# A change to a kernel

A Trainium2 kernel in Tile for eight cores. Each change is traced through the code before it is run; then its result is given, and at the end why.

## The inputs

From the reference program:

~~~python
D_MODEL = 1024
BATCH = 1
SEQ = 1024
DEPTH = 1
HEAD_DIM = 64
HEADS_PER_GROUP = 8
DILATED_GROUPS = ((128, 1), (512, 4), (2048, 16))
N_ATTN_HEADS = HEADS_PER_GROUP * len(DILATED_GROUPS)
ATTN_QKV_WIDTH = N_ATTN_HEADS * HEAD_DIM
ATTN_OUT_WIDTH = HEADS_PER_GROUP * HEAD_DIM
N_FOURIER_GROUPS = 4
FOURIER_GROUP_DIM = 128
FOURIER_WIDTH = N_FOURIER_GROUPS * FOURIER_GROUP_DIM
D_FF = 4 * D_MODEL
NUM_BUCKETS = 32
REL_MAX_DISTANCE = 1024
Q_OFF = 0
K_OFF = Q_OFF + ATTN_QKV_WIDTH
V_OFF = K_OFF + ATTN_QKV_WIDTH
F_OFF = V_OFF + ATTN_QKV_WIDTH
GA_OFF = F_OFF + FOURIER_WIDTH
GF_OFF = GA_OFF + D_MODEL
IN_WIDTH = GF_OFF + D_MODEL
DEEPNORM_ALPHA = (2 * DEPTH) ** 0.25
DEEPNORM_BETA = (8 * DEPTH) ** -0.25
LN_EPS = 1e-5
NEG_INF = -1e30
kernel_name = "hybrid_fourier_dilated_attn_encoder"
_drawn_inputs = setup_float32
def setup_float32(seed: int = 0) -> dict:
    key = jax.random.key(0)
    ks = jax.random.split(key, 16)
    f32 = jnp.float32
    nrm = lambda k, shape, scale: jax.random.normal(k, shape, f32) * scale
    return {
        "x": nrm(ks[0], (BATCH, SEQ, D_MODEL), 1.0),
        "rel_bias": nrm(ks[1], (NUM_BUCKETS, N_ATTN_HEADS), 0.1),
        "w_in": nrm(ks[2], (DEPTH, D_MODEL, IN_WIDTH), D_MODEL ** -0.5),
        "w_fourier_out": nrm(ks[3], (DEPTH, FOURIER_WIDTH, D_MODEL), DEEPNORM_BETA * FOURIER_WIDTH ** -0.5),
        "w_attn_out": nrm(ks[4], (DEPTH, ATTN_OUT_WIDTH, D_MODEL), DEEPNORM_BETA * ATTN_OUT_WIDTH ** -0.5),
        "w_out": nrm(ks[5], (DEPTH, D_MODEL, D_MODEL), DEEPNORM_BETA * D_MODEL ** -0.5),
        "ln1_g": 1.0 + nrm(ks[6], (DEPTH, D_MODEL), 0.02),
        "ln1_b": nrm(ks[7], (DEPTH, D_MODEL), 0.02),
        "w_up": nrm(ks[8], (DEPTH, D_MODEL, D_FF), D_MODEL ** -0.5),
        "b_up": nrm(ks[9], (DEPTH, D_FF), 0.02),
        "w_down": nrm(ks[10], (DEPTH, D_FF, D_MODEL), DEEPNORM_BETA * D_FF ** -0.5),
        "b_down": nrm(ks[11], (DEPTH, D_MODEL), 0.02),
        "ln2_g": 1.0 + nrm(ks[12], (DEPTH, D_MODEL), 0.02),
        "ln2_b": nrm(ks[13], (DEPTH, D_MODEL), 0.02),
    }
def setup_float32(seed=0):
    import zlib
    import numpy as np
    out = dict(_drawn_inputs(seed))
    spreads = {}
    factors = {'rel_bias': 8.0,
     'w_attn_out': 3.436,
     'ln1_b': 2.766,
     'b_up': 4.658,
     'b_down': 3.946,
     'ln2_g': 2.889,
     'ln2_b': 2.747}
    for name, (base, spread) in spreads.items():
        noise = np.random.default_rng([zlib.crc32(name.encode()), seed]).standard_normal(out[name].shape)
        drawn = base * np.exp(spread * noise) if base else spread * noise
        out[name] = __import__('jax').numpy.asarray(drawn.astype(out[name].dtype))
    for name, factor in factors.items():
        out[name] = (out[name] * factor).astype(out[name].dtype)
    return out
def setup_inputs():
    return {k: jnp.asarray(v).astype(jnp.bfloat16) for k, v in setup_float32(0).items()}
~~~

## The kernel

This version passes the check below. Parts that the changes do not touch are left out, as marked.

~~~python
import math
import numpy as np
import ml_dtypes
import concourse.bass as bass
from concourse import mybir
from concourse.masks import make_identity
BF = mybir.dt.bfloat16
F32 = mybir.dt.float32
ACT = mybir.ActivationFunctionType
OP = mybir.AluOpType
GROUPS = [list(range(8))]
ALPHA = 2.0 ** 0.25
MIX = 0.5 / ALPHA
EPS = 1e-5
NEG = -1e30
W = 384
CORES = ("core_a", "core_b", "hbm")
def input_shard_spec():
    return {
        "x": (None, None, CORES),
        "w_fourier_out": (None, None, CORES),
        "w_attn_out": (None, None, CORES),
        "w_up": (None, None, CORES),
        "b_up": (None, CORES),
        "w_down": (None, CORES, None),
    }
def _buckets(rel):
    n = np.abs(rel)
    n_f = np.maximum(n, 1).astype(np.float32)
    large = 8 + (np.log(n_f / 8) / math.log(1024 / 8) * 8).astype(np.int32)
    large = np.minimum(large, 15)
    return (np.where(rel > 0, 16, 0) + np.where(n < 8, n, large)).astype(np.int32)
# ... lines 33 to 45 left out
def _chan_dft():
    ch = np.arange(64)[:, None]
    t = np.zeros((8, 64, 128), np.float64)
    for c in range(8):
        j = 2 * np.arange(64)[None, :] + c % 2
        a = 2 * np.pi * ((ch * j) % 128) / 128
        t[c, :, 0:64] = np.cos(a) * MIX / math.sqrt(128)
        t[c, :, 64:128] = np.sin(a) * MIX / math.sqrt(128)
    return t.reshape(8 * 64, 128).astype(ml_dtypes.bfloat16)
def _fold_sign():
    s = np.ones((8, 128), np.float32)
    s[1::2] = -1.0
    return s.reshape(1024, 1)
def _seq_dft():
    s = np.arange(512)
    a = 2 * np.pi * ((s[:, None] * s[None, :]) % 1024) / 1024
    t = np.stack([np.cos(a) / 32, np.sin(a) / 32], 0)
    return t.reshape(1024, 512).astype(ml_dtypes.bfloat16)
def _f32_consts():
    c = np.zeros((128, 198), np.float32)
    signs = ((1, -1, 1, -1), (1, 1, -1, -1), (1, -1, -1, 1))
    for n, o, at in ((32, 0, lambda b, t: 32 * b + t), (16, 131, lambda b, t: 4 * t + b)):
        for b in range(4):
            for t in range(n):
                for b2 in range(4):
                    c[at(b, t), o + at(b2, t)] = 0.25
                for j in range(3):
                    c[at(b, t), o + 4 * n + j] = signs[j][b]
    return c
def _tail_onehot():
    c = np.zeros((128, 6, 64), np.float32)
    for k in range(4):
        for p in range(128):
            c[p, k, 4 * (p % 16) + k] = 1.0
        for s in range(2):
            for u in range(16):
                c[32 * k + 16 * s + u, 4 + s, 4 * u + k] = 1.0
    return c.reshape(128, 384).astype(ml_dtypes.bfloat16)
def _red_onehot():
    c = np.zeros((128, 2, 32), np.float32)
    for s in range(2):
        for p in range(128):
            c[p, s, 16 * s + p % 16] = 1.0
    return c.reshape(128, 64).astype(ml_dtypes.bfloat16)
def _alt():
    r = np.where(np.arange(512) % 2 == 0, 1.0, -1.0) / 32
    return r.reshape(1, 512).astype(ml_dtypes.bfloat16)
def _weave(a, b):
    n, m = len(a), len(b)
    j = 0
    for i, f in enumerate(a):
        f()
        while j < m and (j + 1) * n <= (i + 1) * m:
            b[j]()
            j += 1
    for f in b[j:]:
        f()
def kernel(tc, ins, outs):
    with tc.manual_schedule():
        _kernel(tc, ins, outs)
def _kernel(tc, ins, outs):
# ... lines 107 to 117 left out
    with (
# ... lines 119 to 121 left out
        tc.tile_pool(name="dr", bufs=1, space=bass.MemoryType.DRAM) as dr,
        nc.allow_non_contiguous_dma(reason="small strided loads"),
        nc.allow_low_precision(reason="bf16 max"),
    ):
        def mm_tile(dt=F32, n=512):
            return ps.tile([128, n], dt, name="mm", tag="mm", bufs=3)
        def s_tile():
            return ps.tile([128, 512], F32, name="s", tag="s", bufs=3)
        def acc_tile():
            return ps.tile([128, 512], F32, name="acc", tag="acc", bufs=1)
        def sm_tile(shape, dt=F32):
            return ps.tile(shape, dt, name="sm", tag="sm", bufs=1)
        wz = sb.tile([128, 512], BF, name="wz")
        nc.vector.memset(wz[:], 0.0)
        def warm(n, w):
            pw = s_tile()
            for i in range(n):
                nc.tensor.matmul(pw[:, 0:w], wz[:, 0:128], wz[:, 0:w], start=True, stop=True, skip_group_check=True)
        warm(5, 512)
        w_in = ins["w_in"][0].rearrange("(k p) c -> p k c", p=128)
        tab = sb.tile([33, 3], BF, name="tab")
        nc.vector.memset(tab[32:33], 1.0)
        xk = sb.tile([128, 8, 128], BF, name="xk")
        nc.sync.dma_start(out=xk[:], in_=ins["x"][0].rearrange("(p t) d -> p t d", t=8))
        pid = nc.sync.partition_id()
        oh = sb.tile([33, 6 * W], BF, name="oh", tag="early2")
        flip = sb.tile([128, 128], BF, name="flip")
        nc.scalar.dma_start(out=oh[:], in_=oh_d[:, :])
        nc.scalar.dma_start(out=flip[:], in_=fl_d[:, :])
        wq = sb.tile([128, 8, 3, 128], BF, name="wq", tag="wqh", bufs=2)
        wv = sb.tile([128, 8, 3, 64], BF, name="wv", tag="wqh", bufs=2)
        def load_qk(g, c):
            o = 1536 * c + 512 * g
            nc.sync.dma_start(out=wq[:, :, g, 64 * c:64 * c + 64], in_=w_in[:, :, o:o + 512][:, :, bass.ds(pid * 64, 64)])
# ... lines 156 to 162 left out
        ident = sb.tile([128, 128], BF, name="ident")
        make_identity(nc, ident[:])
        V = sb.tile([128, 3, 8, 128], BF, name="V")
        nc.vector.memset(V[:, :, :, 64:128], 1.0)
        Q = sb.tile([65, 3, 1024], BF, name="Q")
        K = sb.tile([65, 3, 1024], BF, name="K", tag="kk")
        xm = sb.tile([128, 1024], BF, name="xm")
        xT = sb.tile([128, 8, 1024], BF, name="xT", tag="xt")
        big = sb.tile([128, 8, 1024], BF, name="bigr", tag="big")
        mTs = [sb.tile([128, 2, 8, 32], BF, name=f"mTall{h}") for h in range(2)]
        hTs = [sb.tile([128, 2, 8, 256], BF, name=f"hT{h}") for h in range(2)]
        cm = tc.collective(replica_groups=GROUPS, shared_outs=[xT[:], big[:], mTs[0][:], mTs[1][:], hTs[0][:]], sems=13)
        cc = cm.__enter__()
        def send(i, dst, src, cc=cc, **kw):
            inc = cc.remote_dma_broadcast_einops(dst, src, remote_sem=cc.sems[i], **kw)
            cc.wait_inc(cc.sems[i], inc, acquire=[dst])
        ag = dict(repeat="R p f -> S p R f")
        a2a = dict(rearrange="R p S t -> S p R t")
# ... lines 181 to 183 left out
        def evac_x(cp, a, b):
            cp(xm[:, a:b].rearrange("c (p t) -> c p t", t=8), px[:].rearrange("c (t p) -> c p t", t=8)[:, a // 8:b // 8, :])
# ... lines 186 to 195 left out
        mhalf = sb.tile([128, 2], F32, name="mhalf")
        nc.gpsimd.memset(mhalf[:], -0.5)
        mvs = [sb.tile([128, 6], F32, name=f"mv{i}") for i in range(9)]
        for mv in mvs:
            nc.gpsimd.memset(mv[:, 5:6], math.sqrt(EPS))
        for mv in mvs[0:4]:
            nc.gpsimd.memset(mv[:, 5:6], math.sqrt(EPS) / ALPHA)
        mvh = [sb.tile([128, 2, 6], BF, name=f"mvh{i}") for i in range(7)]
# ... lines 204 to 208 left out
        wf = sb.tile([128, 8, 128], BF, name="wf")
        sg = sb.tile([128, 1], F32, name="sg")
        cd = sb.tile([128, 128], BF, name="cd")
        u_sb = sb.tile([128, 1024], BF, name="u_sb")
        vT = sb.tile([128, 1024], BF, name="vT")
        ue = sb.tile([128, 512], BF, name="ue", tag="ue")
        uo = sb.tile([128, 512], BF, name="uo")
        al = sb.tile([128, 512], BF, name="al")
        z1 = sb.tile([128, 64], BF, name="z1")
        mneg = sb.tile([128, 128], BF, name="mneg")
        wg = sb.tile([128, 8, 2, 128], BF, name="wg")
        sd = sb.tile([128, 2, 4, 512], BF, name="sd", tag="sdd")
        wy = sb.tile([128, 8, 128], BF, name="wy")
        wo = sb.tile([128, 8, 1024], BF, name="wo")
        xo = sb.tile([128, 2, 8, 64], BF, name="xo")
        wu = sb.tile([128, 8, 512], BF, name="wu")
        wd = sb.tile([128, 4, 1024], BF, name="wd")
        def own_order(t, g, n):
            if g == 0:
                return t[:, 512 * n:512 * n + 512]
            m = 64 if g == 2 else 128
            return t.rearrange("c (r p) -> c p r", p=2 * m)[:, m * n:m * n + m, :]
        def by_class(t, g):
            return t if g == 0 else t.rearrange("c (p r) -> c p r", r=8 if g == 2 else 4)
        def evac_qk(n, g, p):
            cp = nc.vector.tensor_copy if g == 1 and n == 0 else nc.scalar.copy
            cp(own_order(Q[0:64, g, :], g, n), by_class(p[0:64, :], g))
            cp(own_order(K[0:64, g, :], g, n), by_class(p[64:128, :], g))
        def proj_qk(n, g):
            p = mm_tile()
            def mm(k):
                nc.tensor.matmul(p[:], wq[:, k, g, :], xT[:, k, n * 512:(n + 1) * 512], start=k == 0, stop=k == 7)
                if k == 7:
                    evac_qk(n, g, p)
            return [lambda k=k: mm(k) for k in range(8)]
        def toks(t, g, i):
            if g == 0:
                return t[:, 128 * i:128 * i + 128]
            if g == 1:
                s = 512 * (i // 4) + i % 4
                return t[:, s:s + 509:4]
            return t[:, i:i + 1017:8]
        mall = sb.tile([128, 24], F32, name="mall")
        def first_pass(g, i, dst):
# ... lines 253 to 258 left out
            elif g == 1:
# ... lines 260 to 263 left out
                n = 192
            else:
                kk, qq = K[0:65, 2, 128 * i:128 * i + 128], Q[0:65, 2, 128 * i:128 * i + 128]
                bias = BN[:, 2, 64:192]
                n = 128
            nc.tensor.matmul(dst[:, 0:n], qq, kk, start=True, stop=True, skip_group_check=True)
            c = g * 8 + i
            def reduce():
                junk = wk.tile([128, 256], BF, name="junk", tag="junk")
                nc.vector.tensor_tensor_reduce(junk[:, 0:n], dst[:, 0:n], bias, 1.0, NEG, OP.add, OP.max, mall[:, c:c + 1])
            return reduce
        def first_pass_pairs(g):
            def pair(i):
                st = s_tile()
                r0 = first_pass(g, i, st[:, 0:256])
                r1 = first_pass(g, i + 1, st[:, 256:512])
                r0()
                r1()
            return [lambda i=i: pair(i) for i in range(0, 8, 2)]
        def proj_v(g):
            p = mm_tile()
            def mm(i, k):
                nc.tensor.matmul(p[:, 64 * i:64 * i + 64], toks(xT[:, k, :], g, i), wv[:, k, g, :], start=k == 0, stop=k == 7, skip_group_check=True)
                if i == 7 and k == 7:
                    (nc.vector.tensor_copy if g else nc.scalar.copy)(V[:, g, :, 0:64], p[:].rearrange("p (i c) -> p i c", i=8))
            return [lambda i=i, k=k: mm(i, k) for i in range(8) for k in range(8)]
        def run(*lists):
            for l in lists:
                for f in l:
                    f()
        def proj_qk0(g, i, p):
            for k in range(8):
                nc.tensor.matmul(p[:, 256 * i:256 * i + 256], wq[:, k, g, :], xT[:, k, 256 * i:256 * i + 256], start=k == 0, stop=k == 7, skip_group_check=True)
            if i:
                evac_qk(0, g, p)
        vsb = sb.tile([1, 6, W], BF, name="vsb", tag="early")
        def bias_rows(a, b):
            for i in range(a, b):
                p = s_tile()
                nc.tensor.matmul(p[0:1, 0:W], tab[:, i % 3:i % 3 + 1], oh[:, i * W:(i + 1) * W], start=True, stop=True)
                if i % 2:
                    nc.scalar.activation(vsb[:, i, :], p[0:1, 0:W], ACT.Copy, scale=8.0)
                else:
                    nc.vector.tensor_scalar(vsb[:, i, :], p[0:1, 0:W], 8.0, None, OP.mult)
        warm(4, 512)
        pq = [mm_tile() for g in range(2)]
# ... lines 310 to 312 left out
        BT = sb.tile([128, 6, 256], BF, name="BT")
        va = vsb[:]
        for i in range(6):
            nc.gpsimd.dma_start(out=BT[:, i, :], in_=bass.AP(va.tensor, va.offset + W * i + 1, [list(va.ap[0]), [1, 128], [1, 256]]))
        nc.vector.memset(wv[0:1, 0, 0, 0:1], 0.0)
        nc.gpsimd.memset(Q[64:65], 0.0)
        nc.gpsimd.memset(cd[64:128], 0.0)
        for t in (ue, uo, u_sb, vT):
            nc.gpsimd.memset(t[64:128], 0.0)
        for t in (al, z1, mneg):
            nc.gpsimd.memset(t[:], 0.0)
        for g in range(3):
            o = 3072 + 512 * g
            nc.sync.dma_start(out=wv[:, :, g, :], in_=w_in[:, :, o:o + 512][:, :, bass.ds(pid * 64, 64)])
        nc.vector.memset(K[64:65], 1.0)
        proj_qk0(0, 1, pq[0])
# ... lines 329 to 331 left out
        nc.vector.memset(wf[0:1, 0, 0:1], 0.0)
        nc.sync.dma_start(out=wf[:], in_=w_in[:, :, 4608:5120][:, :, bass.ds((pid // 2) * 128, 128)])
        nc.sync.dma_start(out=sg[:], in_=sg_d[bass.ds(pid * 128, 128), :])
        nc.sync.dma_start(out=cd[0:64], in_=cd_d[bass.ds(pid * 64, 64), :])
        nc.sync.dma_start(out=al[0:1], in_=al_d[:, :])
        alc = sb.tile([128, 1], BF, name="alc")
        nc.sync.dma_start(out=alc[:], in_=al_d[0:1, 0:128].rearrange("o p -> p o"))
        for f in range(2):
            nc.sync.dma_start(out=sd[:, f], in_=sd_d[512 * f:512 * f + 512, :].rearrange("(t p) s -> p t s", p=128))
        for i in range(2):
            nc.sync.dma_start(out=wg[:, :, i, :], in_=w_in[:, :, 5120 + 1024 * i:6144 + 1024 * i][:, :, bass.ds(pid * 128, 128)])
        nc.sync.dma_start(out=wy[0:64], in_=ins["w_attn_out"][0].rearrange("(r e) c -> e r c", e=64))
        for i in range(2):
            nc.sync.dma_start(
                out=wy[64:128, i:8:2, :], in_=ins["w_fourier_out"][0].rearrange("(g m p) c -> m p g c", g=4, p=2)[:, i])
        def load_wo(i):
            nc.sync.dma_start(out=wo[:, 2 * i:2 * i + 2], in_=ins["w_out"][0, 256 * i:256 * i + 256].rearrange("(k p) c -> p k c", p=128))
        fc = sb.tile([128, 198], F32, name="fc")
        nc.sync.dma_start(out=fc[:], in_=fc_d[:, :])
        fch = sb.tile([128, 131], BF, name="fch")
        run(proj_qk(1, 0), proj_qk(1, 1))
        fp01 = fp0 + fp1
        BN = sb.tile([128, 3, 256], BF, name="BN")
        def unflip(a, b):
            p = s_tile()
            for j in range(a, b):
                nc.tensor.matmul(p[:, 256 * (j - a):256 * (j - a) + 256], flip[:], BT[:, j, :], start=True, stop=True, skip_group_check=True)
            nc.vector.tensor_copy(BN[:, a:b, :].rearrange("p g j -> p (g j)"), p[:, 0:256 * (b - a)])
        unflip(0, 2)
        unflip(2, 3)
        _weave(proj_qk(0, 2) + proj_qk(1, 2), fp01)
        pp = nc.gpsimd.partition_id()
        for h in range(2):
            nc.gpsimd.tensor_copy(xo[:, h], xT[:, :, 512 * h:512 * h + 512][:, :, bass.ds(pp * 64, 64)])
        w64 = sb.tile([128, 8, 64], BF, name="w64")
        nc.gpsimd.tensor_scalar(w64[:], wf[:, :, 64:128], sg[:, 0:1], None, OP.mult)
        nc.gpsimd.tensor_tensor(w64[:], w64[:], wf[:, :, 0:64], OP.add)
        def proj_u():
            p = mm_tile()
            def mm(k):
                for n in range(2):
                    nc.tensor.matmul(p[64 * n:64 * n + 64, :], w64[:, k, :], xT[:, k, n * 512:(n + 1) * 512], start=k == 0, stop=k == 7, skip_group_check=True)
                if k == 7:
                    for n in range(2):
                        nc.scalar.copy(u_sb[0:64, 512 * n:512 * n + 512], p[64 * n:64 * n + 64, :])
            return [lambda k=k: mm(k) for k in range(8)]
        mrow = sb.tile([65, 24, 128], BF, name="mrow", tag="early")
        def negate(a, b):
            nc.vector.tensor_scalar(mneg[:, a:b], mall[:, a:b], -1.0, None, OP.mult)
        def flatten(a, b):
            pm = sm_tile([128, 128], BF)
            nc.tensor.transpose(pm[:], mneg[:], ident[:])
            mT = sb.tile([24, 128], BF, name=f"mT{a}")
            nc.vector.tensor_copy(mT[0:b], pm[0:b])
            nc.gpsimd.dma_start(out=mrow[64:65, a:b], in_=mT[a:b])
        mr0 = mrow[64:65, 0:8, :].rearrange("o a b -> o (a b)")
        mr1 = mrow[64:65, 8:16, :].rearrange("o (h r) p -> o h p r", h=2)
        mr2 = mrow[64:65, 16:24, :].rearrange("o r n -> o n r")
        mt = sb.tile([65, 1024], BF, name="mt", tag="early2")
        def union01(h):
            sl = slice(512 * h, 512 * h + 512)
            nc.vector.tensor_tensor(
                mt[64:65, sl].rearrange("o (p r) -> o p r", r=4), mr0[:, sl].rearrange("o (p r) -> o p r", r=4), mr1[:, h], OP.min)
        negate(0, 16)
        v0, v1, u = proj_v(0), proj_v(1), proj_u()
# ... lines 397 to 402 left out
        union01(0)
        nc.gpsimd.memset(wo[0:1, 0, 0:1], 0.0)
        for i in range(4):
            load_wo(i)
        gb = sb.tile([128, 5, 256], BF, name="gb")
        def load_gb(i, nm):
            for c in range(4):
                nc.sync.dma_start(out=gb[32 * c:32 * c + 32, i, :], in_=ins[nm][0:1, 256 * c:256 * c + 256].to_broadcast([32, 256]))
        load_gb(0, "ln1_g")
        load_gb(1, "ln1_b")
        bu16 = sb.tile([128, 4], BF, name="bu16")
        nc.sync.dma_start(out=bu16[:], in_=ins["b_up"][0].rearrange("(m p) -> p m", p=128))
        ro = sb.tile([128, 2, 32], BF, name="ro")
        nc.sync.dma_start(out=ro[:].rearrange("p s t -> p (s t)"), in_=ro_d[:, :])
        load_gb(2, "b_down")
        load_gb(3, "ln2_g")
        load_gb(4, "ln2_b")
        to = sb.tile([128, 6, 64], BF, name="to")
        nc.sync.dma_start(out=to[:].rearrange("p s t -> p (s t)"), in_=to_d[:, :])
        gb2 = sb.tile([64, 2, 256], BF, name="gb2")
        for i, nm in enumerate(("ln2_g", "ln2_b")):
            for c in range(4):
                nc.sync.dma_start(out=gb2[c:c + 61:4, i, :], in_=ins[nm][0:1, 256 * c:256 * c + 256].to_broadcast([16, 256]))
        nc.scalar.preload_act_table_set("natural_log_exp_and_others")
        run(u)
        tgs = {}
        def gate(h, i):
            p = mm_tile()
            def mm(k):
                nc.tensor.matmul(p[:], wg[:, k, i, :], xT[:, k, 512 * h:512 * h + 512], start=k == 0, stop=k == 7)
            def act():
                tg = sb.tile([128, 512], BF, name=f"tg{h}{i}")
                nc.scalar.activation(tg[:], p[:], ACT.Tanh, scale=0.5)
                tgs[h, i] = tg
            return [lambda k=k: mm(k) for k in range(8)], act
        def union_max(h):
            sl = slice(512 * h, 512 * h + 512)
            nc.vector.tensor_tensor(
                Q[64:65, 0, sl].rearrange("o (n r) -> o n r", r=8), mt[64:65, sl].rearrange("o (n r) -> o n r", r=8), mr2[:, 64 * h:64 * h + 64, :], OP.min)
            nc.vector.tensor_copy(own_order(Q[64:65, 1, :], 1, h), by_class(Q[64:65, 0, sl], 1))
            nc.vector.tensor_copy(own_order(Q[64:65, 2, :], 2, h), by_class(Q[64:65, 0, sl], 2))
        tgs = {}
        aF = sb.tile([128, 1024], BF, name="aF")
        zc = sb.tile([128, 4, 64], BF, name="zc")
        zs = sb.tile([128, 4, 64], BF, name="zs")
        def fourier_channels():
            pz = mm_tile()
            for t in range(4):
                nc.tensor.matmul(pz[:, 64 * t:64 * t + 64], ue[:, 128 * t:128 * t + 128], cd[:, 0:64], start=True, stop=True, skip_group_check=True)
                nc.tensor.matmul(pz[:, 256 + 64 * t:320 + 64 * t], uo[:, 128 * t:128 * t + 128], cd[:, 64:128], start=True, stop=True, skip_group_check=True)
            pz1 = sm_tile([128, 64])
            nc.tensor.matmul(pz1[:], u_sb[:, 512:640], cd[:, 0:64], start=True, stop=True)
            nc.vector.tensor_copy(zc[:].rearrange("p t j -> p (t j)"), pz[:, 0:256])
            nc.vector.tensor_copy(zs[:].rearrange("p t j -> p (t j)"), pz[:, 256:512])
            nc.vector.tensor_copy(z1[0:1], pz1[0:1])
        eo = sb.tile([64, 512], F32, name="eo")
        def fourier_tokens():
            pf = mm_tile()
            tail = []
            def other_half():
                pe = tail[0]
                nc.vector.tensor_tensor(aF[64:128, 513:1024], pf[0:64, 511:0:-1], eo[:, 511:0:-1], OP.add)
                nc.vector.tensor_copy(aF[64:128, 512:513], pe[:])
                send(12, big[64:128, :, 512:1024], aF[64:128, 512:1024], **ag)
            def mm(t):
                nc.tensor.matmul(pf[0:64, :], zc[:, t, :], sd[:, 0, t, :], start=t == 0, stop=False, skip_group_check=True)
                nc.tensor.matmul(pf[64:128, :], zs[:, t, :], sd[:, 1, t, :], start=t == 0, stop=t == 3, skip_group_check=True)
            def last():
                nc.tensor.matmul(pf[0:64, :], z1[:], al[:], start=False, stop=True, skip_group_check=True)
                pe = sm_tile([64, 1])
                for t in range(4):
                    nc.tensor.matmul(pe[:], zc[:, t, :], alc[:], start=t == 0, stop=False)
                nc.tensor.matmul(pe[:], z1[:], al[:, 0:1], start=False, stop=True)
                nc.scalar.copy(eo[:], pf[64:128, :])
                nc.vector.tensor_tensor(aF[64:128, 0:512], pf[0:64, :], eo[:], OP.subtract)
                tail.append(pe)
                send(4, big[64:128, :, 0:512], aF[64:128, 0:512], **ag)
            return [lambda t=t: mm(t) for t in range(4)] + [last, other_half]
        def view(t, start, step, n):
            return t[:, start:start + step * (n - 1) + 1:step] if step > 1 else t[:, start:start + n]
        def banks(h):
            r, out = [], []
# ... lines 485 to 504 left out
        def second_pass(h):
# ... lines 506 to 508 left out
            def scores(bi):
                regs, adds, used = bk[bi]
                st = s_tile()
                for i, (o, n, m, bias) in enumerate(adds):
                    t = st[:, o:o + m * n].rearrange("p (m n) -> p m n", m=m)
                    nc.tensor.matmul(t, flip[:], bias.unsqueeze(1).to_broadcast([128, m, n]), start=i == 0, stop=False, skip_group_check=True)
                for i, (g, vt, k0, q0, n, s0, sp, o) in enumerate(regs):
                    nc.tensor.matmul(
                        st[:, o:o + n], K[0:65, g, k0:k0 + 128], Q[0:65, g, q0:q0 + n], start=False, stop=i == len(regs) - 1, skip_group_check=True)
                pt = wk.tile([128, 512], BF, name="pt", tag="pt", bufs=3)
                nc.scalar.activation(pt[:, 0:used], st[:, 0:used], ACT.Exp, scale=0.125)
                pts.append(pt)
            def values(bi):
                regs, adds, used = bk[bi]
                for ri, (g, vt, k0, q0, n, s0, sp, o) in enumerate(regs):
                    nc.tensor.matmul(
                        view(acc[:], s0 - 512 * h, sp, n), V[:, g, vt, :], pts[bi][:, o:o + n],
                        start=bi == 0 and ri == 0, stop=bi == len(bk) - 1 and ri == len(regs) - 1, skip_group_check=True)
            nb = len(bk)
            def step(b):
                if b < nb:
                    scores(b)
                if b >= 2:
                    values(b - 2)
            def divide():
                rec = wk.tile([64, 512], F32, name="rec", tag="rec", bufs=1)
                nc.scalar.activation(rec[:], acc[64:128, :], ACT.Ln)
                nc.scalar.activation(rec[:], rec[:], ACT.Exp, scale=-1.0)
                nc.vector.scalar_tensor_tensor(aF[0:64, 512 * h:512 * h + 512], acc[0:64, :], MIX, rec[:], OP.mult, OP.mult)
            return [lambda b=b: step(b) for b in range(nb + 2)], divide
        def merge(h):
# ... lines 540 to 544 left out
            m1 = wk.tile([128, 2, 8, 32], BF, name="m1", tag="m1", bufs=1)
            m2 = wk.tile([128, 2, 8, 32], BF, name="m2", tag="m2", bufs=1)
            mg = sb.tile([128, 2, 8, 32], BF, name=f"mg{h}")
            def part(t, q):
                return t.rearrange("p (s q t) -> p q s t", s=8, q=2)[:, q]
            for q in range(2):
                nc.vector.scalar_tensor_tensor(m1[:, q], part(tgs[h, 0][:], q), 1.0, part(ya[:], q), OP.add, OP.mult)
                nc.vector.scalar_tensor_tensor(m2[:, q], part(tgs[h, 1][:], q), 1.0, part(yf[:], q), OP.add, OP.mult)
                nc.vector.tensor_tensor(mg[:, q], m1[:, q], m2[:, q], OP.add)
                send((10 if h else 5) + q, mTs[h][:, q], mg[:, q], **a2a)
        def ln_a(r, mv, o=0, pair=False):
            st6 = ln_stats(r)
            return ln_aggr(st6, mv, o, pair)
        def ln_stats(r):
            st6 = wk.tile([128, 6], F32, name="st6", tag="st6")[0:r.shape[0]]
            nc.vector.bn_stats(st6, r)
            return st6
        def ln_aggr(st6, mv, o=0, pair=False):
            n = st6.shape[0]
            nc.vector.bn_aggr(mv[0:n, 0:2], st6)
            if not pair:
                nc.vector.tensor_tensor(mv[0:n, 2:5], mv[0:n, 0:1].to_broadcast([n, 3]), fc[0:n, o + n:o + n + 3], OP.mult)
                return mv[0:n]
            m2 = mvh[mvs.index(mv)]
            nc.vector.tensor_copy(m2[:, 0, 0:2], mv[:, 0:2])
            nc.vector.tensor_tensor(m2[:, 1, 0:2], mv[:, 0:2], m2[:, 0, 0:2], OP.subtract)
            nc.vector.tensor_tensor(
                m2[:, :, 2:5], m2[:, :, 0:1].to_broadcast([128, 2, 3]), fch[:, 128:131].unsqueeze(1).to_broadcast([128, 2, 3]), OP.mult)
            return m2
        def ln_b(mv, o=0, pst=None):
            n = mv.shape[0]
            pst = sm_tile([128, 6]) if pst is None else pst
            if len(mv.shape) == 3:
                for i in range(2):
                    nc.tensor.matmul(pst[:, 0:6], fch[:, 0:128], mv[:, i, :], start=i == 0, stop=i == 1)
                return pst[:, 0:6]
            nc.tensor.matmul(pst[0:n, 0:6], fc[0:n, o:o + n], mv, start=True, stop=True)
            return pst[0:n, 0:6]
        def ln_c(r, gs, dst, pst):
            a, b, c = ln_steps(r, gs, dst, pst)
            a()
            b()
            return c
        def ln_steps(r, gs, dst, pst):
            n = r.shape[0]
            rstd = wk.tile([128, 1], F32, name="rstd", tag="rstd", bufs=3)[0:n]
            t = wk.tile([128, 256], F32, name="lnt", tag="lnt", bufs=3)[0:n]
            def scale():
                vv = wk.tile([128, 1], F32, name="vv", tag="vv")[0:n]
                jk = wk.tile([128, 4], F32, name="jk", tag="jk")[0:n]
                sv = wk.tile([128, 4], F32, name="sv", tag="sv")[0:n]
                nc.vector.tensor_copy(sv, pst[:, 2:6])
                nc.vector.tensor_tensor_reduce(jk, sv, sv, 1.0, pst[:, 1:2], OP.mult, OP.add, vv)
                nc.gpsimd.tensor_tensor(rstd, vv, mhalf[0:n, 0:1], OP.pow)
            return (
                scale,
                lambda: nc.vector.scalar_tensor_tensor(t, r, pst[:, 0:1], gs[0], OP.subtract, OP.mult),
                lambda: nc.vector.scalar_tensor_tensor(dst, t, rstd[:, 0:1], gs[1], OP.mult, OP.add))
        hss = [sb.tile([128, 2, 256], BF, name=f"hs{h}") for h in range(2)]
        hls = [sb.tile([128, 2, 8, 32], BF, name=f"hl{h}") for h in range(2)]
        hb2 = sb.tile([128, 4, 2, 256], BF, name="hb2")
        def out_proj(h, q):
            po = s_tile()
            r1s[h, q] = po[:, 0:256]
            def mm(r):
                for c in range(4):
                    nc.tensor.matmul(
                        po[32 * c:32 * c + 32, 0:256], mTs[h][:, q, r, :], wo[:, r, 256 * c:256 * c + 256],
                        start=r == 0, stop=r == 7, skip_group_check=True)
                for k in range(8 if r == 0 else 0):
                    c, o = k // 2, 128 * (k % 2)
                    nc.tensor.matmul(
                        po[32 * c:32 * c + 32, o:o + 128], xo[:, h, k, 32 * q:32 * q + 32], ident[:], start=False, stop=False, skip_group_check=True)
            return [lambda r=r: mm(r) for r in range(8)]
        r1s = {}
        def ln1_c(h, q, pst):
            return ln_c(r1s[h, q], (gb[:, 0, :], gb[:, 1, :]), hss[h][:, q, :], pst)
        def ln1_t(h, q):
            pt = mm_tile(BF, 512)
            for c in range(2):
                nc.tensor.transpose(pt[:, c * 128:(c + 1) * 128], hss[h][:, q, c * 128:(c + 1) * 128], ident[:])
            dst = hls[h][:, q].rearrange("p (b c) t -> p c b t", c=2)
            src = pt[:, 0:256].rearrange("p (c b t) -> p c b t", c=2, b=4)
            nc.vector.tensor_copy(dst, src)
        def residual2(h):
            for q in range(2):
                i = 2 * h + q
                hb = wk.tile([128, 256], F32, name="hb", tag="hb")
                nc.vector.scalar_tensor_tensor(hb[:], hss[h][:, q, :], ALPHA, gb[:, 2, :], OP.mult, OP.add)
                nc.gpsimd.tensor_copy(hb2[:, i, 0, :], hb[:])
                nc.gpsimd.tensor_tensor(hb2[:, i, 1, :], hb[:], hb2[:, i, 0, :], OP.subtract)
        nc.gpsimd.memset(uo[0:64, 0:1], 0.0)
        nc.gpsimd.tensor_copy(ue[0:64, 0:1], u_sb[0:64, 0:1])
        nc.gpsimd.tensor_tensor(ue[0:64, 1:512], u_sb[0:64, 1:512], u_sb[0:64, 1023:512:-1], OP.add)
        nc.gpsimd.tensor_tensor(uo[0:64, 1:512], u_sb[0:64, 1:512], u_sb[0:64, 1023:512:-1], OP.subtract)
        union_max(0)
        pv = mm_tile()
        for k in range(8):
            for n in range(2):
                nc.tensor.matmul(pv[64 * n:64 * n + 64, :], wv[:, k, 2, :], xT[:, k, n * 512:(n + 1) * 512], start=k == 0, stop=k == 7, skip_group_check=True)
        for n in range(2):
            nc.vector.tensor_copy(own_order(vT[0:64], 2, n), by_class(pv[64 * n:64 * n + 64, :], 2))
        steps, divide = second_pass(0)
        run(steps[0:2])
        run(v1[32:])
        fourier_channels()
        run(steps[2:3])
        pv2 = mm_tile()
        for i in range(8):
            nc.tensor.matmul(pv2[:, 64 * i:64 * i + 64], vT[:, 128 * i:128 * i + 128], ident[:, 0:64], start=True, stop=True, skip_group_check=True)
        nc.vector.tensor_copy(V[:, 2, :, 0:64], pv2[:].rearrange("p (i c) -> p i c", i=8))
        run(steps[3:4])
        ft = fourier_tokens()
        run(ft[0:5], steps[4:5])
        g0, act0 = gate(0, 0)
        run(g0[0:1], steps[5:])
        divide()
        send(3, big[0:64, :, 0:512], aF[0:64, 0:512], **ag)
        run(ft[5:])
        union01(1)
        union_max(1)
        run(g0[1:], [act0])
        g1, act1 = gate(0, 1)
        run(g1, [act1])
        steps, divide = second_pass(1)
        run(steps[0:1])
        merge(0)
        bu = sb.tile([128, 4], F32, name="bu")
        nc.gpsimd.tensor_copy(bu[:], bu16[:])
        nc.gpsimd.tensor_copy(fch[:], fc[:, 0:131])
        nc.vector.memset(wu[0:1, 0, 0:1], 0.0)
        for i in range(2):
            nc.sync.dma_start(out=wu[:, 4 * i:4 * i + 4], in_=ins["w_up"][0, 512 * i:512 * i + 512].rearrange("(k p) c -> p k c", p=128))
        g0, act0 = gate(1, 0)
        g1, act1 = gate(1, 1)
        run(steps[1:4], g0[0:1])
        run(out_proj(0, 0))
        mv0 = ln_a(r1s[0, 0], mvs[0])
        run(out_proj(0, 1))
        run(g0[1:2])
        end = ln1_c(0, 0, ln_b(mv0))
        st6 = ln_stats(r1s[0, 1])
        end()
        mv1 = ln_aggr(st6, mvs[1])
        run(g0[2:8], [act0])
        run(g1[0:1])
# ... lines 691 to 701 left out
        for i in range(2):
            nc.sync.dma_start(out=wd[:, 2 * i:2 * i + 2], in_=ins["w_down"][0, 256 * i:256 * i + 256].rearrange("(k p) c -> p k c", p=128))
        residual2(0)
        e_all = sb.tile([128, 8, 1024], BF, name="e_all", tag="xt")
        oa = sb.tile([128, 4, 8, 256], BF, name="oa", tag="big")
        dd = sb.tile([128, 4, 1024], BF, name="dd", tag="sdd")
        os_ = sb.tile([128, 4, 256], BF, name="os_")
        h1s = [sb.tile([128, 4, 512], BF, name=f"h1{h}", tag="wqh", bufs=2) for h in range(2)]
        def mlp_up(h, m, split=False):
            p0 = mm_tile()
            p1 = mm_tile() if split else None
            a = wk.tile([128, 512], BF, name="a", tag="a")
            def part(q):
                c = slice(0, 256) if split else slice(256 * q, 256 * q + 256)
                o = (p1 if split and q else p0)[:, c].rearrange("p (s r u) -> p s r u", s=2, r=8)
                for k in range(8):
                    r = hTs[h][:, q, :, 32 * k:32 * k + 32].rearrange("p r (s u) -> p s r u", s=2)
                    nc.tensor.matmul(o, wu[:, k, m * 128:(m + 1) * 128], r, start=k == 0, stop=k == 7, skip_group_check=True)
                if split:
                    nc.scalar.activation(a[:, 256 * q:256 * q + 256], (p1 if q else p0)[:, 0:256], ACT.Relu, bias=bu[:, m:m + 1])
                elif q:
                    nc.scalar.activation(a[:], p0[:], ACT.Relu, bias=bu[:, m:m + 1])
                if q:
                    nc.vector.tensor_tensor(h1s[h][:, m, :], a[:], a[:], OP.mult)
            return [lambda q=q: part(q) for q in range(2)]
        def mlp_down(cc, h, s):
            d = dd[:, s, :]
            last = h == 1 and s == 3
            j = 4 * h + s
            p0, p1 = s_tile() if j in (0, 3) else mm_tile(), acc_tile() if s % 2 else mm_tile() if j else s_tile()
            p2 = mm_tile() if last else p1
            def exchange(a, b, i):
                dst = e_all[:, j, a:b]
                inc = cc.remote_dma_broadcast_einops(dst, d[:, a:b], remote_sem=cc.sems[i], rearrange="R (S t) f -> S (R t) f", sizes={"t": 16})
                cc.wait_inc(cc.sems[i], inc, acquire=[dst])
            def mm(c, m):
                w = h1s[h][:, m, 128 * s:128 * s + 128]
                if c and last:
                    nc.tensor.matmul(p1[:, 0:256], w, wd[:, m, 512:768], start=m == 0, stop=m == 3)
                    nc.tensor.matmul(p2[:, 0:256], w, wd[:, m, 768:1024], start=m == 0, stop=m == 3)
                else:
                    nc.tensor.matmul((p1 if c else p0)[:], w, wd[:, m, 512 * c:512 * c + 512], start=m == 0, stop=m == 3)
            def first():
                nc.scalar.copy(d[:, 0:512], p0[:])
                if last:
                    exchange(0, 512, j)
            def second():
                if last:
                    nc.vector.tensor_copy(d[:, 512:768], p1[:, 0:256])
                    nc.scalar.copy(d[:, 768:1024], p2[:, 0:256])
                    exchange(512, 1024, 14)
                else:
                    (nc.scalar.copy if j in (1, 6) else nc.vector.tensor_copy)(d[:, 512:1024], p1[:])
                    exchange(0, 1024, j)
            def part(i):
                a, b = ((0, 4), (4, 5), (5, 8))[i]
                seq = ((0, 0), (0, 1), (0, 2), (1, 0), (1, 1), (1, 2), (0, 3), (1, 3)) if s == 0 else [(c, m) for c in range(2) for m in range(4)]
                for c, m in seq[a:b]:
                    mm(c, m)
                    if (c, m) == ((0, 3) if s == 0 else (1, 0)):
                        first()
                if i == 2:
                    second()
            return [lambda i=i: part(i) for i in range(3)]
        def fin_start(h, q):
            pr = s_tile()
            for i in range(2):
                nc.tensor.matmul(pr[:, 0:256], ident[:], hb2[:, 2 * h + q, i, :], start=i == 0, stop=False, skip_group_check=True)
            return pr
        def reduce(pr, h, s):
            for c in range(4):
                nc.tensor.matmul(
                    pr[32 * c:32 * c + 32, 0:256], ro[:, s % 2, :], e_all[:, 4 * h + s, 256 * c:256 * c + 256],
                    start=False, stop=s % 2 == 1, skip_group_check=True)
        def fin_c(h, q, pr, pst):
            return ln_steps(pr[:, 0:256], (gb[:, 3, :], gb[:, 4, :]), os_[:, 2 * h + q, :], pst)
        def fin_send(cc, h, q):
            i = 2 * h + q
            send(8 + i, oa[:, i], os_[:, i, :], cc=cc, **ag)
            for c in range(4):
                o = out[0, 512 * h:512 * h + 512, 256 * c:256 * c + 256].rearrange("(r q t) f -> q t r f", r=8, q=2)
                nc.sync.dma_start(out=o[q], in_=oa[32 * c:32 * c + 32, i])
        os2 = sb.tile([64, 2, 256], BF, name="os2", tag="ue")
        oa2 = oa[0:64, 3, :, :], sb.tile([64, 8, 256], BF, name="oa2", tag="kk")[:]
        def tail_start(s):
            pr = s_tile()
            for i in range(2):
                nc.tensor.matmul(pr[0:64, 0:256], to[:, 4 + s, :], hb2[:, 3, i, :], start=i == 0, stop=False, skip_group_check=True)
            return pr[0:64, 0:256]
        def tail_reduce(pr, s, c):
            for b in (2 * c, 2 * c + 1):
                nc.tensor.matmul(pr, to[:, b, :], e_all[:, 6 + s, 256 * b:256 * b + 256], start=False, stop=b == 3, skip_group_check=True)
        def tail_c(pr, s, pst):
            return ln_steps(pr, (gb2[:, 0, :], gb2[:, 1, :]), os2[:, s, :], pst)
        def tail_send(cc, s):
            dst = oa2[s]
            o = out[0, 512:1024, :].rearrange("(r q s u) (b f) -> q s (u b) r f", r=8, q=2, s=2, b=4)[1, s]
            if s == 0:
                send(11, dst, os2[:, 0, :], cc=cc, **ag)
                nc.scalar.dma_start(out=o, in_=dst)
                return
            for i in range(2):
                p = slice(32 * i, 32 * i + 32)
                send(15 + i, dst[p], os2[p, 1, :], cc=cc, **ag)
            for i in range(2):
                p = slice(32 * i, 32 * i + 32)
                (nc.scalar if i else nc.sync).dma_start(out=o[p], in_=dst[p])
        u0, u1 = mlp_up(0, 0, True), mlp_up(0, 1, True)
        run(u0[0:1], u1[0:1], steps[5:6], u0[1:], steps[6:])
        divide()
        send(9, big[0:64, :, 512:1024], aF[0:64, 512:1024], **ag)
        run(u1[1:])
        run(mlp_up(0, 2))
        run(mlp_up(0, 3))
        merge(1)
        cm.__exit__(None, None, None)
        with tc.collective(replica_groups=GROUPS, shared_outs=[e_all[:], oa[:], oa2[1], hTs[1][:]], sems=17, stream="mlp") as cc:
            run(mlp_down(cc, 0, 0))
            run(out_proj(1, 0))
            mv0 = ln_a(r1s[1, 0], mvs[2], 0, True)
            run(out_proj(1, 1))
            d = mlp_down(cc, 0, 1)
            run(d[0:1])
            end = ln1_c(1, 0, ln_b(mv0))
            st6 = ln_stats(r1s[1, 1])
            end()
            mv1 = ln_aggr(st6, mvs[3], 0, True)
            run(d[1:])
            d = mlp_down(cc, 0, 2)
            run(d[0:1])
            ln1_t(1, 0)
            send(12, hTs[1][:, 0], hls[1][:, 0].rearrange("p b t -> p (b t)"), cc=cc, **ag)
            run(d[1:2])
            end = ln1_c(1, 1, ln_b(mv1))
            end()
            run(d[2:])
            d = mlp_down(cc, 0, 3)
            run(d[0:1])
            ln1_t(1, 1)
            send(13, hTs[1][:, 1], hls[1][:, 1].rearrange("p b t -> p (b t)"), cc=cc, **ag)
# ... lines 842 to 844 left out
            run(u0[0:1])
            pr = fin_start(0, 0)
            reduce(pr, 0, 0)
            reduce(pr, 0, 1)
            mv = ln_a(pr[:, 0:256], mvs[4], 0, True)
            run(u1[0:1], u0[1:])
            run(fin_c(0, 0, pr, ln_b(mv)))
            fin_send(cc, 0, 0)
            pr = fin_start(0, 1)
            reduce(pr, 0, 2)
            reduce(pr, 0, 3)
            run(u1[1:])
            mv = ln_a(pr[:, 0:256], mvs[5], 0, True)
            run(mlp_up(1, 2))
            run(fin_c(0, 1, pr, ln_b(mv)))
            fin_send(cc, 0, 1)
            run(mlp_up(1, 3))
            run(mlp_down(cc, 1, 0))
            run(mlp_down(cc, 1, 1))
            pr = fin_start(1, 0)
            prt = [tail_start(i) for i in range(2)]
            run(mlp_down(cc, 1, 2))
            reduce(pr, 1, 0)
            reduce(pr, 1, 1)
            mv = ln_a(pr[:, 0:256], mvs[6])
            d = mlp_down(cc, 1, 3)
            run(d[0:1])
            qs = fin_c(1, 0, pr, ln_b(mv))
            run(qs[0:2], d[1:], qs[2:])
            fin_send(cc, 1, 0)
            for c in range(2):
                tail_reduce(prt[0], 0, c)
            mv = ln_a(prt[0], mvs[7], 131)
            for c in range(2):
                tail_reduce(prt[1], 1, c)
            t0 = tail_c(prt[0], 0, ln_b(mv, 131, mm_tile()))
            st6 = ln_stats(prt[1])
            t0[0]()
            mv = ln_aggr(st6, mvs[8], 131)
            t1 = tail_c(prt[1], 1, ln_b(mv, 131, acc_tile()))
            t0[1]()
            t1[0]()
            t0[2]()
            tail_send(cc, 0)
            t1[1]()
            t1[2]()
            tail_send(cc, 1)
~~~

## The check

Each version is built for the chip and then run in the instruction-level simulator with its race detector on. The run must end, and the outputs must be finite and agree with the reference within bounds. A version can fail by a data race, a semaphore race, a deadlock, NaN or inf, wrong values, a read of memory that it has not written, or a refusal by the build. The simulator fills memory that was never written with NaN and refuses most reads of bytes that still belong to an earlier tile. Tile gives a tile its slot at its first write; tiles of one tag take their slots in the order in which the code first writes them, while other ready work may be reordered; a deadlock over slots is found when the kernel is built.

## Change 1, to the kernel above

~~~diff
--- before.py
+++ after.py
@@ -602,7 +602,7 @@
                 lambda: nc.vector.scalar_tensor_tensor(dst, t, rstd[:, 0:1], gs[1], OP.mult, OP.add))
         hss = [sb.tile([128, 2, 256], BF, name=f"hs{h}") for h in range(2)]
         hls = [sb.tile([128, 2, 8, 32], BF, name=f"hl{h}") for h in range(2)]
-        hb2 = sb.tile([128, 4, 2, 256], BF, name="hb2")
+        hb2 = sb.tile([128, 4, 256], BF, name="hb2")
         def out_proj(h, q):
             po = s_tile()
             r1s[h, q] = po[:, 0:256]
@@ -628,15 +628,7 @@
             nc.vector.tensor_copy(dst, src)
         def residual2(h):
             for q in range(2):
-                i = 2 * h + q
-                hb = wk.tile([128, 256], F32, name="hb", tag="hb")
-                nc.vector.scalar_tensor_tensor(hb[:], hss[h][:, q, :], ALPHA, gb[:, 2, :], OP.mult, OP.add)
-                nc.gpsimd.tensor_copy(hb2[:, i, 0, :], hb[:])
-                nc.gpsimd.tensor_tensor(hb2[:, i, 1, :], hb[:], hb2[:, i, 0, :], OP.subtract)
-        nc.gpsimd.memset(uo[0:64, 0:1], 0.0)
-        nc.gpsimd.tensor_copy(ue[0:64, 0:1], u_sb[0:64, 0:1])
-        nc.gpsimd.tensor_tensor(ue[0:64, 1:512], u_sb[0:64, 1:512], u_sb[0:64, 1023:512:-1], OP.add)
-        nc.gpsimd.tensor_tensor(uo[0:64, 1:512], u_sb[0:64, 1:512], u_sb[0:64, 1023:512:-1], OP.subtract)
+                nc.vector.scalar_tensor_tensor(hb2[:, 2 * h + q], hss[h][:, q, :], ALPHA, gb[:, 2, :], OP.mult, OP.add)
         union_max(0)
         pv = mm_tile()
         for k in range(8):
@@ -765,8 +757,7 @@
             return [lambda i=i: part(i) for i in range(3)]
         def fin_start(h, q):
             pr = s_tile()
-            for i in range(2):
-                nc.tensor.matmul(pr[:, 0:256], ident[:], hb2[:, 2 * h + q, i, :], start=i == 0, stop=False, skip_group_check=True)
+            nc.tensor.matmul(pr[:, 0:256], ident[:], hb2[:, 2 * h + q, :], start=True, stop=False, skip_group_check=True)
             return pr
         def reduce(pr, h, s):
             for c in range(4):
@@ -775,18 +766,19 @@
                     start=False, stop=s % 2 == 1, skip_group_check=True)
         def fin_c(h, q, pr, pst):
             return ln_steps(pr[:, 0:256], (gb[:, 3, :], gb[:, 4, :]), os_[:, 2 * h + q, :], pst)
+        def fin_store(eng, h, q, a, b):
+            for c in range(a, b):
+                o = out[0, 512 * h:512 * h + 512, 256 * c:256 * c + 256].rearrange("(r q t) f -> q t r f", r=8, q=2)
+                eng.dma_start(out=o[q], in_=oa[32 * c:32 * c + 32, 2 * h + q])
         def fin_send(cc, h, q):
             i = 2 * h + q
             send(8 + i, oa[:, i], os_[:, i, :], cc=cc, **ag)
-            for c in range(4):
-                o = out[0, 512 * h:512 * h + 512, 256 * c:256 * c + 256].rearrange("(r q t) f -> q t r f", r=8, q=2)
-                nc.sync.dma_start(out=o[q], in_=oa[32 * c:32 * c + 32, i])
+            fin_store(nc.sync, h, q, 0, 2 if i == 2 else 4)
         os2 = sb.tile([64, 2, 256], BF, name="os2", tag="ue")
         oa2 = oa[0:64, 3, :, :], sb.tile([64, 8, 256], BF, name="oa2", tag="kk")[:]
         def tail_start(s):
             pr = s_tile()
-            for i in range(2):
-                nc.tensor.matmul(pr[0:64, 0:256], to[:, 4 + s, :], hb2[:, 3, i, :], start=i == 0, stop=False, skip_group_check=True)
+            nc.tensor.matmul(pr[0:64, 0:256], to[:, 4 + s, :], hb2[:, 3, :], start=True, stop=False, skip_group_check=True)
             return pr[0:64, 0:256]
         def tail_reduce(pr, s, c):
             for b in (2 * c, 2 * c + 1):
@@ -798,14 +790,16 @@
             o = out[0, 512:1024, :].rearrange("(r q s u) (b f) -> q s (u b) r f", r=8, q=2, s=2, b=4)[1, s]
             if s == 0:
                 send(11, dst, os2[:, 0, :], cc=cc, **ag)
-                nc.scalar.dma_start(out=o, in_=dst)
+                nc.sync.dma_start(out=o, in_=dst)
                 return
             for i in range(2):
                 p = slice(32 * i, 32 * i + 32)
                 send(15 + i, dst[p], os2[p, 1, :], cc=cc, **ag)
+            nc.vector.tensor_copy(oa[64:128, 2, 0, 0:1], oa[64:128, 2, 0, 0:1])
+            fin_store(nc.scalar, 1, 0, 2, 4)
             for i in range(2):
                 p = slice(32 * i, 32 * i + 32)
-                (nc.scalar if i else nc.sync).dma_start(out=o[p], in_=dst[p])
+                (nc.sync if i else nc.scalar).dma_start(out=o[p], in_=dst[p])
         u0, u1 = mlp_up(0, 0, True), mlp_up(0, 1, True)
         run(u0[0:1], u1[0:1], steps[5:6], u0[1:], steps[6:])
         divide()
@@ -879,8 +873,8 @@
                 tail_reduce(prt[1], 1, c)
             t0 = tail_c(prt[0], 0, ln_b(mv, 131, mm_tile()))
             st6 = ln_stats(prt[1])
+            mv = ln_aggr(st6, mvs[8], 131)
             t0[0]()
-            mv = ln_aggr(st6, mvs[8], 131)
             t1 = tail_c(prt[1], 1, ln_b(mv, 131, acc_tile()))
             t0[1]()
             t1[0]()
~~~

### Trace

1. The diff in order.
 - `hb2` changes from [128, 4, 2, 256] to [128, 4, 256] bf16, 4096 to 2048 bytes per partition.
 - `residual2` drops the float32 `hb` (tag `hb`) and the high/low split, and writes `hb2[:, 2 * h + q]` with one VectorE op.
 - In the same hunk, four GpSimd lines after `residual2` go: a memset of `uo[0:64, 0:1]`, a copy into `ue[0:64, 0:1]`, and the add and subtract into `ue[0:64, 1:512]` and `uo[0:64, 1:512]`.
 - `fin_start` uses one matmul with `start=True`.
 - `fin_store` is new. `fin_send` stores c = 0, 1 for i = 2 and c = 0..3 otherwise.
 - `tail_start` uses one matmul.
 - `tail_send` swaps its store queues, adds a VectorE self-copy of `oa[64:128, 2, 0, 0:1]`, and stores c = 2, 3 on the scalar queue.
 - At the end, `ln_aggr` into `mvs[8]` moves before `t0[0]()`.

2. `hb2` shapes. `hb2[:, 2 * h + q]` is [128, 256], as are `hss[h][:, q, :]` and `gb[:, 2, :]`. Indices run over 0, 1 for h = 0 and 2, 3 for h = 1. The readers `hb2[:, 2 * h + q, :]` and `hb2[:, 3, :]` have the same rank and 256 columns. The operands are all SBUF and start at partition 0, so the VectorE two-input quadrant hazard is not met. Space shrinks. The shapes agree.

3. Does one rounding of the residual matter? The old pair carried the rounding remainder in `hb2[:, i, 1, :]`; now the residual is rounded to bf16, with a relative error near 2^-9. The normalized result goes to bf16 `os_` or `os2` anyway. This is an error of the size of one output rounding, not a structural one. The bounds are not printed, so a small risk stays open.

4. `start` flags in `fin_start` and `tail_start`. Before, i = 0 had start and i = 1 did not. Now the single matmul starts, over columns 0:256 and 128 (or 64) output partitions. The Trainium skill's PSUM page states that a `first_mm` matmul clears the written bits of its bank over the quadrants it writes and overwrites, and a later matmul without it adds. `reduce` adds with `start=False` on partitions 32c to 32c+31, all inside the 128 just written. `tail_reduce` adds onto the same 64 partitions, with its last stop at b = 3. The group is intact.

5. `fin_store` ranges. Calls (0,0), (0,1) give i = 0, 1 and c = 0..3 on sync. Call (1,0) gives i = 2 and c = 0, 1 on sync; `tail_send(cc, 1)` later adds `fin_store(nc.scalar, 1, 0, 2, 4)`, so c = 2, 3. The slices `oa[32 * c:32 * c + 32, 2]` are partitions 64:96 and 96:128. Every output block is stored once.

6. Can the scalar stores read `oa` before the remote data arrives? `send(10, oa[:, 2], ...)` runs `cc.wait_inc(cc.sems[10], inc, acquire=[dst])` with dst covering all 128 partitions. The VectorE self-copy comes later in the code and touches `oa[64:128, 2, 0, 0:1]`, so it depends on that acquire; both scalar stores include that column, so they depend on the copy. The sync stores of c = 0, 1 cover partitions 0:64, disjoint from the copy. `oa2[0]` is `oa[0:64, 3]`, another index. The copy is a legal SBUF copy at partition 64. No unordered pair is visible.

7. The swapped stores in `tail_send`. Slice i = 0 on scalar and i = 1 on sync each read `dst[p]` after its own `send(15 + i, ...)` acquire. `o` keeps its shape. Only the issuing engine differs.

8. The moved `ln_aggr`. `t0` was already built with `ln_b(mv, 131, mm_tile())` from the `mvs[7]` result, so rebinding `mv` does not alter it. `ln_aggr(st6, mvs[8], 131)` needs only `st6` from `ln_stats(prt[1])`, which precedes it. `t0[0]` writes `vv`, `jk`, `sv`, `rstd`, none used by `ln_aggr`. It closes as a plain reorder.

9. The four removed GpSimd lines: who now writes `ue[0:64]` and `uo[0:64]`? The printed writers of these names were:
 - `for t in (ue, uo, u_sb, vT): nc.gpsimd.memset(t[64:128], 0.0)`, rows 64 to 127 only;
 - the four removed lines, rows 0 to 63.
 The new text adds no replacement. `proj_u` writes only `u_sb[0:64, ...]` at k = 7. A left-out line cannot hold the same fold in the old version's place, since the removed lines themselves did it after `run(u)`, and the diff adds nothing in any left-out part.

10. Are those rows read? `fourier_channels()` still runs after `run(v1[32:])`. Trip t = 0: `nc.tensor.matmul(pz[:, 0:64], ue[:, 0:128], cd[:, 0:64], ...)` takes all 128 partitions of `ue`, and `pz[:, 256:320]` takes `uo[:, 0:128]` with `cd[:, 64:128]`. Trip t = 2 reads columns 256:384, and t = 3 reads 384:512. Each reads rows 0:64 that nothing filled. The K dimension is the partition, so every output sums over these 64 rows, and no zero in `cd` can hide them, since NaN times anything is NaN.

11. What do those bytes hold? `ue` is the first tile of tag `ue` (`os2` comes later), and `uo` has a tag of its own name, so no printed earlier tile owned the slots. Their rows 0:64 were never written, and the simulator fills such memory with NaN. That is not an earlier tile's bytes, so the ownership refusal does not apply; the read returns NaN. `pz` then is NaN in all 512 columns.

12. Propagation. `zc` and `zs` are copied from `pz`, `fourier_tokens` multiplies them into `pf` rows 0:64 and 64:128, `aF[64:128]` takes the sum and difference, and `send(4, ...)` and `send(12, ...)` spread it to all cores. The merge feeds `out_proj`, and the layer norm spreads a NaN across its row, so the outputs are not finite. No wait is missing: the removed lines' dependencies went with them, so `fourier_channels` just runs without its producer.

13. Weighing. The store changes, flags, reorder and shapes close in steps 2 and 4 to 8; the rounding in step 3 is only a mild possibility. The removal in steps 9 to 12 is certain on every schedule and met first, in the Fourier channel matmuls. Its cause is a read of never-written rows; with the NaN fill it should show as NaN on the way, the alternative report being the unwritten read itself. The forecast is failure by NaN.

Verdict before the run: it produces NaN or inf (chance of passing: 3 in 100).

### Result

The version read memory that it had not written, or went out of bounds.

~~~text
concourse.bass_interp.WorkerFailure: Worker process crashed during simulation: 1 (exit code 1), 2 (exit code 1), 3 (exit code 1), 4 (exit code 1), 5 (exit code 1), 6 (exit code 1), 7 (exit code 1), 8 (exit code 1)
Worker 1 raised RuntimeError: Attempt to read data for sbuf tensor ue_223 (id: 46) accessed memory that's partially uninitialized
(The other workers' errors are in this exception's `raised`, and on stderr.)
~~~

## Why change 1 failed

Another version passed the same check. Against the failing version:

~~~diff
--- before.py
+++ after.py
@@ -629,6 +629,10 @@
         def residual2(h):
             for q in range(2):
                 nc.vector.scalar_tensor_tensor(hb2[:, 2 * h + q], hss[h][:, q, :], ALPHA, gb[:, 2, :], OP.mult, OP.add)
+        nc.gpsimd.memset(uo[0:64, 0:1], 0.0)
+        nc.gpsimd.tensor_copy(ue[0:64, 0:1], u_sb[0:64, 0:1])
+        nc.gpsimd.tensor_tensor(ue[0:64, 1:512], u_sb[0:64, 1:512], u_sb[0:64, 1023:512:-1], OP.add)
+        nc.gpsimd.tensor_tensor(uo[0:64, 1:512], u_sb[0:64, 1:512], u_sb[0:64, 1023:512:-1], OP.subtract)
         union_max(0)
         pv = mm_tile()
         for k in range(8):
~~~

The deciding rule is the message's: the simulator refuses a plain matmul's read of an SBUF operand with unwritten bytes, here in `ue`. Change 1 deleted the only printed writers of rows 0:64 of `ue` and `uo`: the memset of `uo[0:64, 0:1]`, the copy into `ue[0:64, 0:1]`, and the add and subtract of `u_sb[0:64, 1:512]` with its mirror. What remains is `nc.gpsimd.memset(t[64:128], 0.0)`, so half of each tile is written, which matches "partially uninitialized". `fourier_channels()` still runs, and `ue[:, 128 * t:128 * t + 128]` takes all 128 partitions as a matmul operand. The message does not name the instruction; likely it is the first of those, t = 0. `uo` has the same hole and is read next.

The repair's four lines restore the writers: column 0 and columns 1:512, together all 512 columns of rows 0:64 of both tiles. That is a cure, because the folded Fourier data exists again. On a chip (not run) the damage would be real: by the code, rows 0:64 of `cd` hold the transform's coefficients, so leftover bytes would enter `zc` and `zs` and then the outputs.

The trace in hindsight. Steps 9 and 10 decided it: deleted writers, surviving full-height readers. The cause was right, but the kind of failure was not: the forecast was NaN, while the run stopped at a refused read.

Step 11 is false: "the read returns NaN". The message shows that the read itself was refused. Step 12's "the outputs are not finite" is therefore not what happened; no output was reached. Step 13's "it should show as NaN on the way" is false in the same way; the alternative it named, "the unwritten read itself", is what occurred.

The other version passed with only these four lines added, which settles step 3's doubt about rounding for this check, and no second fault was named.

To carry over. When a change deletes a block beside an unrelated rewrite, list each tile the block wrote and look for surviving readers of those partitions; a matmul that takes all 128 partitions needs every row written, and this simulator refuses the read itself.
